# A change to a kernel

A Trainium2 kernel in raw Bass. Each change is traced through the code before it is run; then its result is given, and at the end why.

## The inputs

From the reference program:

~~~python
D_MODEL = 1024
BATCH = 1
SEQ = 256
DEPTH = 2
N_HEADS = 8
QK_NOPE_DIM = 128
QK_ROPE_DIM = 64
QK_DIM = QK_NOPE_DIM + QK_ROPE_DIM
V_HEAD_DIM = 128
Q_LORA_RANK = 384
KV_LORA_RANK = 256
ROPE_THETA = 10000.0
Q_BLOCK = 128
POOL_WINDOWS = (2, 4, 8, 16)
N_POOL_GROUPS = 4
POOL_GROUP_DIM = 128
POOL_DIM = N_POOL_GROUPS * POOL_GROUP_DIM
N_BRANCHES = 2
IN_DIM = POOL_DIM + Q_LORA_RANK + KV_LORA_RANK + QK_ROPE_DIM + N_BRANCHES * D_MODEL
SPLIT_POINTS = (POOL_DIM,
                POOL_DIM + Q_LORA_RANK,
                POOL_DIM + Q_LORA_RANK + KV_LORA_RANK,
                POOL_DIM + Q_LORA_RANK + KV_LORA_RANK + QK_ROPE_DIM)
D_FF = 2816
NORM_EPS = 1e-6
kernel_name = "macaron_gated_pool_mla_trunk"
_drawn_inputs = setup_inputs
def setup_inputs(seed: int = 0) -> dict:
    key = jax.random.key(seed)
    ks = jax.random.split(key, 24)
    f32 = jnp.float32
    def w(k, shape, fan_in):
        return jax.random.normal(k, shape, f32) * (fan_in ** -0.5)
    def gain(k, shape):
        return 1.0 + 0.02 * jax.random.normal(k, shape, f32)
    L, D = DEPTH, D_MODEL
    offsets = jax.random.randint(ks[1], (BATCH, 1), 0, 4096, dtype=jnp.int32)
    positions = offsets + jnp.arange(SEQ, dtype=jnp.int32)[None, :]
    return {
        "x": jax.random.normal(ks[0], (BATCH, SEQ, D), f32),
        "positions": positions,
        "norm_ffn1": gain(ks[2], (L, D)),
        "ffn1_up": w(ks[3], (L, D, 2 * D_FF), D),
        "ffn1_down": w(ks[4], (L, D_FF, D), D_FF),
        "norm_mix": gain(ks[5], (L, D)),
        "w_in": w(ks[6], (L, D, IN_DIM), D),
        "b_gate": 0.02 * jax.random.normal(ks[7], (L, N_BRANCHES * D), f32),
        "pool_maps": w(ks[8], (L, N_POOL_GROUPS, POOL_GROUP_DIM, POOL_GROUP_DIM), POOL_GROUP_DIM),
        "pool_scale": 1.0 + 0.1 * jax.random.normal(ks[9], (L, POOL_DIM), f32),
        "w_pool_proj": w(ks[10], (L, POOL_DIM, D), POOL_DIM),
        "q_latent_norm": gain(ks[11], (L, Q_LORA_RANK)),
        "w_uq": w(ks[12], (L, Q_LORA_RANK, N_HEADS * QK_DIM), Q_LORA_RANK),
        "kv_latent_norm": gain(ks[13], (L, KV_LORA_RANK)),
        "w_ukv": w(ks[14], (L, KV_LORA_RANK, N_HEADS * (QK_NOPE_DIM + V_HEAD_DIM)), KV_LORA_RANK),
        "w_attn_proj": w(ks[15], (L, N_HEADS * V_HEAD_DIM, D), N_HEADS * V_HEAD_DIM),
        "w_out": w(ks[16], (L, D, D), D),
        "norm_ffn2": gain(ks[17], (L, D)),
        "ffn2_up": w(ks[18], (L, D, 2 * D_FF), D),
        "ffn2_down": w(ks[19], (L, D_FF, D), D_FF),
        "final_norm": gain(ks[20], (D,)),
    }
def setup_inputs(seed=0):
    import zlib
    import numpy as np
    out = dict(_drawn_inputs(seed))
    spreads = {}
    factors = {'norm_ffn1': 4.667,
     'norm_mix': 4.07,
     'b_gate': 8.0,
     'q_latent_norm': 8.0,
     'kv_latent_norm': 8.0,
     'norm_ffn2': 5.67,
     'final_norm': 2.956}
    for name, (base, spread) in spreads.items():
        noise = np.random.default_rng([zlib.crc32(name.encode()), seed]).standard_normal(out[name].shape)
        drawn = base * np.exp(spread * noise) if base else spread * noise
        out[name] = __import__('jax').numpy.asarray(drawn.astype(out[name].dtype))
    for name, factor in factors.items():
        out[name] = (out[name] * factor).astype(out[name].dtype)
    return out
~~~

## The kernel

This version passes the check below. Parts that the changes do not touch are left out, as marked.

~~~python
import numpy as np
from contextlib import ExitStack
import concourse.bass as bass
from concourse import mybir
F32 = mybir.dt.float32
F32R = mybir.dt.float32r
I32 = mybir.dt.int32
ACT = mybir.ActivationFunctionType
ALU = mybir.AluOpType
AX = mybir.AxisListType
P = 128
S, D, DEPTH = 256, 1024, 2
TB = S // P
KD = D // P
HEADS, NOPE, ROPE, VD = 8, 128, 64, 128
QK = NOPE + ROPE
QR, KVR = 384, 256
WINDOWS = (2, 4, 8, 16)
PG = len(WINDOWS)
# ... lines 20 to 22 left out
EPS = 1e-6
THETA = 10000.0
SCALE = float(QK) ** -0.5
MASKED = -1e30
CH = 256
# ... lines 28 to 33 stand in the diff
C_POOL, C_Q, C_KV, C_GATE = 0, POOL, POOL + QR, POOL + QR + KVR + ROPE
KVW = KVR + ROPE
FFN_GROUPS = 3 * NCH
M_Q, M_KV, M_POOL, M_G0, M_G1, M_G2, M_MAPS, M_G3 = 0, 2, 4, 6, 8, 10, 12, 13
# ... lines 38 to 41 left out
MIX_GROUPS = M_WO + 4
MIX0 = FFN_GROUPS
FFN2_0 = FFN_GROUPS + MIX_GROUPS
GROUPS = 2 * FFN_GROUPS + MIX_GROUPS
# ... lines 46 to 55 left out
NORM_T_BANK = ((6, 7), (0, 2))
MERGE_T_BANK = ((6, 7), (3, 1))
def shape_constants():
    ident = np.eye(P, dtype=np.float32)
# ... lines 60 to 69 left out
    half = ROPE // 2
    freq = np.float32(THETA) ** (-np.arange(0, ROPE, 2, dtype=np.float32) / np.float32(ROPE))
    freq = freq.astype(np.float32)
    quarter = np.float32(np.pi / 2)
# ... lines 74 to 85 left out
class Event:
    def __init__(self, sem, per_layer, first=0):
        self.sem, self.per_layer, self.first = sem, per_layer, first
    def upto(self, layer, n):
        return layer * self.per_layer + (n + self.first)
def trunk(nc, x_in, positions, gains, ffn1_up, ffn1_down, w_in, b_gate, pool_maps, pool_scale,
          w_pool_proj, q_latent_norm, w_uq, kv_latent_norm, w_ukv, w_attn_proj, w_out,
          ffn2_up, ffn2_down, c_ident, c_causal, c_window, c_inv_count, c_rotary, out):
    with ExitStack() as ctx:
        def sb(name, shape, dt=F32):
            return ctx.enter_context(nc.sbuf_tensor(name, shape, dt))
        def sem(name):
            return ctx.enter_context(nc.semaphore(name))
        def event(name, per_layer, first=0):
            return Event(sem(name), per_layer, first)
        x = sb("x", [P, TB, D])
        xs = sb("xs", [P, TB, D])
        raw = sb("raw", [P, RING, GROUP])
        w_hi = sb("w_hi", [P, RING, GROUP], F32R)
        w_lo = sb("w_lo", [P, RING, GROUP], F32R)
        xT = sb("xT", [P, 2, KD, S], F32R)
        pair1 = sb("pair1", [P, 2, KD, S], F32R)
        small_T = sb("small_T", [P, 2, 4 * S], F32R)
# ... lines 109 to 114 left out
        ident = sb("ident", [P, P])
# ... lines 116 to 118 left out
        gain = sb("gain", [P, D])
# ... lines 120 to 123 left out
        stat = sb("stat", [P, 32])
        psum = ctx.enter_context(nc.psum_tensor("psum", [P, 8, N512], F32))
# ... lines 126 to 141 left out
        NSQ, NMS, NRS = 0, 2, 4
        LSQ, LMS, LRS = 6, 10, 14
        SMX, SNM, SSUM, SINV = 18, 22, 26, 28
        stat2 = sb("stat2", [P, 2, 16])
        half_neg, neg_one = sb("half_neg", [P, 2]), sb("neg_one", [P, 4])
# ... lines 147 to 154 left out
        causal_f = turns[:, 0:P]
        window_f = gates[:, 1, 2 * S:8 * S]
        square_junk = scores[:, :, :].rearrange("p a n -> p (a n)")[:, 0:D]
# ... lines 158 to 173 stand in the diff
        normed = [event(f"normed{h}", 3 * TB, TB) for h in range(2)]
        norm_tr = event("norm_tr", 3 * QUARTERS, QUARTERS)
        norm_hi = event("norm_hi", 3 * QUARTERS, QUARTERS)
        norm_lo = event("norm_lo", 3 * QUARTERS, QUARTERS)
        sq_done = event("sq_done", 3 * TB)
        ms_done = event("ms_done", 3 * TB)
        rstd_done = event("rstd_done", 3 * TB)
        gu_done = event("gu_done", 2 * NCH)
# ... lines 182 to 186 left out
        y_done = event("y_done", 3 + 2 + 3)
# ... lines 188 to 209 left out
        ups, downs = (ffn1_up, ffn2_up), (ffn1_down, ffn2_down)
        def blk(t):
            return slice(t * P, (t + 1) * P)
        def flat(v, i):
            return v[:, i].rearrange("p a n -> p (a n)")
        def products(eng, L, ev, i, t, g):
            if t == 0:
                eng.wait_ge(ev.sem, ev.upto(L, i + 1))
            else:
                eng.wait_ge(w_used.sem, w_used.upto(L, g + 1))
        def quarter(s, h, t):
            return QUARTERS * (s - 1) + TB * h + t + 1
        def normed_count(s, t):
            return TB * (s - 1) + t + 1
        def half(h):
            return slice(h * N512, (h + 1) * N512)
        def part_count(p, part):
            return PART_ORDER.index((p, part)) + 1
        def y_ready(eng, L, s, h, t):
            n = TB * h + t
            if s != 2:
                g = FFN_GROUPS if s == 1 else GROUPS
                if n == 3:
                    eng.wait_ge(w_used.sem, w_used.upto(L, g))
# ... lines 234 to 239 left out
        def tr_view(bank):
            return psum[:, bank, :].rearrange("p (k n) -> p k n", k=4)
# ... lines 242 to 273 left out
        def split_pieces(m):
# ... lines 275 to 284 left out
            def src(a, b):
# ... lines 286 to 293 left out
        def _(sp):
            def load(L, q, r, src, dst=None):
# ... lines 296 to 298 left out
                sp.wait_ge(w_lo_done.sem, w_lo_done.upto(L, RING * q + r + 1 - RING))
                sp.sem_inc(loads_begun, 1)
                sp.dma_start(dst, src).then_inc(raw_landed[r], 16)
            def load_up(L, f, q, r, j, a):
                src = ups[f][L, a * 4 * P:(a + 1) * 4 * P, :].rearrange("(k p) (u n) -> p k u n", p=P, u=2)
                dst = raw[:, r, :].rearrange("p (k u n) -> p k u n", k=4, u=2)
                load(L, q, r, src[:, :, 0, bass.ds(j * CH, CH)], dst[:, :, 0, :])
# ... lines 306 to 330 stand in the diff
                return pool.dma_start(dst, src.to_broadcast(list(dst.shape))).then_inc(landed, 16)
# ... lines 332 to 338 stand in the diff
                    pool.dma_start(pos_col_i[:, :], positions.rearrange("b (t p) -> p (b t)", p=P)).then_inc(pos_landed, 16)
                pool.dma_start(causal_f, c_causal).then_inc(const_landed, 16)
                pool.dma_start(window_f, c_window).then_inc(const_landed, 16)
# ... lines 342 to 344 left out
            def rsqrt(dst, src, width, done):
                return pool.tensor_tensor(dst, src, half_neg[:, 0:width], ALU.pow).then_inc(done.sem, 1)
            def norm_rsqrt(L, s):
                for t in range(TB):
                    pool.wait_ge(ms_done.sem, ms_done.upto(L, TB * s + t + 1))
                    rsqrt(stat[:, NRS + t:NRS + t + 1], stat[:, NMS + t:NMS + t + 1], 1, rstd_done)
# ... lines 351 to 362 left out
            def rotary_angles():
# ... lines 364 to 371 left out
                pool.wait_ge(ident_landed, 16)
# ... lines 373 to 386 left out
            def normalise(L, p):
                row, st = scores[:, p % 2, :], stat2[:, p % 2, :]
                pool.wait_ge(exp_done.sem, exp_done.upto(L, p + 1))
                pool.tensor_tensor(st[:, 12:16], st[:, 8:12], neg_one[:, :], ALU.pow).then_inc(inv_done.sem, 1)
# ... lines 391 to 395 left out
            def gained(h, t):
                pool.tensor_tensor(xs[:, t, half(h)], x[:, t, half(h)], gain[:, half(h)],
                                   ALU.mult).then_inc(normed[h].sem, 1)
            def second_half(L, s):
                pool.wait_ge(gain_landed, (L * 3 + s) * 16)
                for t in range(TB):
                    pool.wait_ge(x_ready.sem, x_ready.upto(L, quarter(s, 1, t)))
                    gained(1, t)
            def next_gain(L, s):
                for h in range(2):
                    pool.wait_ge(normed[h].sem, normed[h].upto(L, normed_count(s, TB - 1)))
                broadcast(gain[:, :], gains[bass.ds(L * 3 + s + 1, 1), :], gain_landed)
            pool.wait_ge(exponent_set, 2)
            def rest(L):
# ... lines 410 to 417 left out
                for i in range(2):
                    pool.wait_ge(lat_ms.sem, lat_ms.upto(L, i + 1))
                    rs = stat[:, LRS + 2 * i:LRS + 2 * i + 2]
                    rsqrt(rs, stat[:, LMS + 2 * i:LMS + 2 * i + 2], 2, lat_rstd)
                    pool.wait_ge(lat_rstd.sem, lat_rstd.upto(L, i + 1))
                    pool.tensor_tensor(rs, rs, stat[:, NRS:NRS + TB], ALU.mult).then_inc(lat_scale.sem, 1)
                for p in range(PAIRS):
                    normalise(L, p)
# ... lines 426 to 455 stand in the diff
                else:
                    r = m - MIX_GROUPS
                    split(L, FFN2_0 // RING, r, None, UPS[r] + 1)
            def high(L, after, n, dst, src, done):
                act.wait_ge(after.sem, after.upto(L, n))
                act.activation(dst, src, ACT.Copy).then_inc(done.sem, 1)
            def squares(L, s):
                for t in range(TB):
                    act.wait_ge(x_ready.sem, x_ready.upto(L, quarter(s, 1, t)))
                    if t:
# ... lines 466 to 475 stand in the diff
                if isinstance(j, int) and j == 0:
                    act.wait_ge(rstd_done.sem, rstd_done.upto(L, 2 * TB * f + TB))
                for t in range(TB):
                    products(act, L, gu_done, f * NCH + j, t, gu_group(f, j))
                    act.activation(silu_sb[:, t, :], psum[:, GU_BANK + t, 0:CH], ACT.Silu,
                                   scale=rstd(t)).then_inc(silu_done.sem, 1)
            def hidden(L, f, j):
                high(L, hid_tr, f * NCH + j + 1, small_T[:, 0, hid_cols(j)], psum[:, TR_BANK, :], hid_hi)
            def ffn(L, f):
                q0 = f * FFN2_0 // RING
# ... lines 486 to 488 left out
                with nc.scalar.Fori(1, NCH - 1) as j:
# ... lines 490 to 493 left out
                    split(L, q0 + j + 1, 0, None, u0 + j + 2)
                j = NCH - 1
                split(L, q0 + j, 1, None, (f + 1) * UPS[1])
                hidden(L, f, j - 1)
                split(L, q0 + j, 2, None, u2 + UPS[2])
# ... lines 499 to 504 stand in the diff
                    src = psum[:, 2 + part, :]
                    if part == QRO:
                        high(L, rope_done, p + 1, flat(pair(p, part), 0), src, part_hi)
                        continue
                    if part == VV and p >= 2:
                        act.wait_ge(pv_done.sem, pv_done.upto(L, p - 1))
                    part_products(act, L, p, part)
                    act.activation(flat(pair(p, part), 0), src, ACT.Copy).then_inc(part_hi.sem, 1)
            def softmax(L, p):
# ... lines 514 to 516 left out
                for i, (cols, bank) in enumerate(zip(ROWS, (6, 6, 7, 7))):
                    n = cols.stop - cols.start
                    src = psum[:, bank, (i % 2) * n:(i % 2 + 1) * n]
# ... lines 520 to 531 left out
            def latent_squares(L, i):
                done, m, bank, dst, n = ((q_done, M_Q, 4, qlat_s, QR), (kv_done, M_KV, 2, kvlat_s, KVR))[i]
                for t in range(TB):
                    products(act, L, done, 0, t, MIX0 + m + 1)
                    act.wait_ge(rstd_done.sem, rstd_done.upto(L, TB + t + 1))
                    c = LSQ + 2 * i + t
                    act.activation(dst[:, t, 0:n], psum[:, bank + t, 0:n], ACT.Square, scale=rstd(t),
                                   accum_out=stat[:, c:c + 1]).then_inc(lat_sq.sem, 1)
# ... lines 540 to 543 left out
            def mixer(L):
# ... lines 545 to 551 left out
                for t in range(TB):
                    products(act, L, xp_done, 0, t, MIX0 + M_POOL + 1)
                    act.activation(xpt[:, 0, t, :], psum[:, 6 + t, :], ACT.Copy, scale=rstd(t)).then_inc(xp_hi.sem, 1)
# ... lines 555 to 615 left out
                split_mix(L, 33)
                split_mix(L, 34)
                norm(L, 2, 0)
            def merge_norm(L, h):
# ... lines 620 to 637 stand in the diff
                norm(L, 1, 0)
                split_mix(L, 2)
                norm(L, 1, 1)
                squares(L, 1)
                mixer(L)
                split(L, FFN2_0 // RING, 2, None, UPS[2] + 1)
                norm(L, 2, 1)
# ... lines 645 to 651 stand in the diff
                return dve.scalar_tensor_tensor(out=dst, in0=a, scalar=c, in1=b, op0=ALU.mult, op1=ALU.add)
            def times(dst, a, b):
                return dve.tensor_tensor(dst, a, b, ALU.mult)
            def minus(dst, a, b):
                return dve.tensor_tensor(dst, a, b, ALU.subtract)
            def split(L, q, r, m=None):
                dve.wait_ge(w_hi_done.sem, w_hi_done.upto(L, RING * q + r + 1))
                for dst, src in split_pieces(m):
                    last = minus(dst(w_lo[:, r, :]), src(raw[:, r, :]), dst(w_hi[:, r, :].bitcast(F32)))
                last.then_inc(w_lo_done.sem, 1)
# ... lines 662 to 666 left out
            def low(L, high_done, n, dst, src, hi, done):
                dve.wait_ge(high_done.sem, high_done.upto(L, n))
                minus(dst, src, hi.bitcast(F32)).then_inc(done.sem, 1)
            def update(L, s, h, t):
                y_ready(dve, L, s, h, t)
                bank = 2 * t + h
                mul_add(x[:, t, half(h)], psum[:, bank, :], 1.0 if s == 2 else 0.5,
                        x[:, t, half(h)]).then_inc(x_ready.sem, 1)
                if h == 0:
                    dve.wait_ge(x_ready.sem, x_ready.upto(L, quarter(s, h, t)))
                    gained(t)
            def gained(t):
                times(xs[:, t, half(0)], x[:, t, half(0)], gain[:, half(0)]).then_inc(normed[0].sem, 1)
            def mean_squares(L, s):
                for t in range(TB):
                    dve.wait_ge(sq_done.sem, sq_done.upto(L, TB * s + t + 1))
                    dve.tensor_scalar(stat[:, NMS + t:NMS + t + 1], stat[:, NSQ + t:NSQ + t + 1], 1.0 / D, EPS,
                                      ALU.mult, ALU.add).then_inc(ms_done.sem, 1)
            def norm_low(L, s, h, t):
                low(L, norm_hi, quarter(s, h, t), xT[:, 1, 4 * h:4 * h + 4, blk(t)],
                    tr_view(NORM_T_BANK[h][t]), xT[:, 0, 4 * h:4 * h + 4, blk(t)], norm_lo)
            def rstd(t):
                return stat[:, NRS + t:NRS + t + 1]
            def into_mixer(L):
                dve.wait_ge(gain_landed, (L * 3 + 1) * 16)
# ... lines 692 to 695 left out
                norm_low(L, 1, 0, 1)
                update(L, 1, 1, 1)
                split_mix(L, 1)
                norm_low(L, 1, 1, 0)
# ... lines 700 to 705 stand in the diff
                update(L, 2, 0, 1)
                split_mix(L, 33)
                split_mix(L, 34)
                norm_low(L, 2, 0, 0)
# ... lines 710 to 716 left out
            def hidden_product(L, f, j):
                for t in range(TB):
                    n = (f * NCH + j) * TB + t + 1
                    dve.wait_ge(silu_done.sem, silu_done.upto(L, n))
                    dve.scalar_tensor_tensor(out=act_sb[:, t, :], in0=psum[:, GU_BANK + t, CH:2 * CH], scalar=rstd(t),
                                             in1=silu_sb[:, t, :], op0=ALU.mult, op1=ALU.mult).then_inc(act_done.sem, 1)
# ... lines 723 to 725 left out
            def ffn(L, f):
                q0 = f * FFN2_0 // RING
# ... lines 728 to 735 left out
                j = NCH - 1
                split(L, q0 + j, 1)
                hidden(L, f, j - 1)
                split(L, q0 + j, 2)
# ... lines 740 to 745 stand in the diff
                    g = gates[:, t, c * N512:(c + 1) * N512]
                    dve.wait_ge(bias_landed, (L + 1) * 16 * TB)
                    products(dve, L, gate_done, c, t, MIX0 + (M_G0, M_G1, M_G2, M_G3)[c] + 1)
                    mul_add(g, psum[:, t, :], rstd(t), g).then_inc(gate_biased.sem, 1)
            def latent_norm(L, i):
                bank, dst, n, g0 = ((4, qlat_s, QR, 0), (2, kvlat_s, KVR, QR))[i]
# ... lines 752 to 759 left out
            def latent_mean_squares(L, i):
                n = (QR, KVR)[i]
                dve.wait_ge(lat_sq.sem, lat_sq.upto(L, 2 * i + 2))
                dve.tensor_scalar(stat[:, LMS + 2 * i:LMS + 2 * i + 2], stat[:, LSQ + 2 * i:LSQ + 2 * i + 2],
                                  1.0 / n, EPS, ALU.mult, ALU.add).then_inc(lat_ms.sem, 1)
            def rotate_key(L):
# ... lines 766 to 776 left out
                for i in range(2):
                    dve.tensor_tensor(kvlat_s[:, :, KVR + i * ROPE:KVR + (i + 1) * ROPE], rot_a, rot_b,
                                      ALU.add).then_inc(krot_step.sem, 1)
# ... lines 780 to 784 left out
            def pool_scale_rows(L, i):
                products(dve, L, pool_done, 0, i, MIX0 + M_MAPS)
                src = banks(6)
# ... lines 788 to 792 left out
                else:
                    scale = pscale[:, bass.ds(L, 1), :].rearrange("p l g -> p (l g)")
# ... lines 795 to 801 left out
            def operands(L, p, which):
                for part in which:
                    src = psum[:, 2 + part, :]
# ... lines 805 to 838 left out
            def mixer(L):
# ... lines 840 to 915 left out
                merge_low(L, 0, 1)
                gate_b(L, 1)
                merge_low(L, 1, 0)
# ... lines 919 to 954 stand in the diff
                nc.tensor.matmul(dst, a_hi, b_hi, start=first, stop=False)
                nc.tensor.matmul(dst, a_hi, b_lo, start=False, stop=False)
                return nc.tensor.matmul(dst, a_lo, b_hi, start=False, stop=last)
            def wait(ev, L, n):
                pe.wait_ge(ev.sem, ev.upto(L, n))
            def weights(L, q, r):
                wait(w_lo_done, L, RING * q + r + 1)
                return w_hi[:, r, :], w_lo[:, r, :]
            def mix_weights(L, m):
                return weights(L, (MIX0 + m) // RING, m % RING)
            def tiles(dst, src, count, done=None):
                for k in range(count):
                    last = nc.tensor.transpose(dst[:, k * P:(k + 1) * P], src[:, k * P:(k + 1) * P], ident[:, :])
                if done is not None:
                    last.then_inc(done.sem, 1)
                return last
            def turn_norm(L, s, h, t):
                wait(normed[h], L, normed_count(s, t))
                tiles(psum[:, NORM_T_BANK[h][t], :], xs[:, t, half(h)], 4, norm_tr)
# ... lines 974 to 987 stand in the diff
                                      first=(a == 0 and k == 0), last=(a == halves - 1 and k == 3))
# ... lines 989 to 1004 stand in the diff
                    for k in range(KCH):
                        last = nc.tensor.transpose(psum[:, TR_BANK, k * S + t * P:k * S + (t + 1) * P],
                                                   act_sb[:, t, k * P:(k + 1) * P], ident[:, :])
                last.then_inc(hid_tr.sem, 1)
            def down(L, f, q, r, j, between=None):
                hi, lo = weights(L, q, r)
# ... lines 1011 to 1017 stand in the diff
                    for k in range(KCH):
                        cols = slice(k * D + n * N512, k * D + (n + 1) * N512)
                        tile = slice(at + k * S + t * P, at + k * S + (t + 1) * P)
                        last = passes(psum[:, 2 * t + n, :], small_T[:, 0, tile], small_T[:, 1, tile],
                                      hi[:, cols], lo[:, cols], first=(first and k == 0),
                                      last=(final and k == KCH - 1))
                    if final and i < 3:
                        last.then_inc(y_done.sem, 1)
                last.then_inc(w_used.sem, 1)
# ... lines 1027 to 1038 stand in the diff
                    w = weights(L, q0 + j - 1, 2)
                    project(w, N512, gu, 0, xT, 2,
                            before=lambda t: wait(act_done, L, (f * NCH + j - 1) * TB + t + 1))
                    turn_hidden(L, f, j - 1)
# ... lines 1043 to 1047 left out
                def turn_next(i):
                    if i == 3:
                        turn_norm(L, 2 * f + 1, 0, 0)
                chunk(1)
# ... lines 1052 to 1059 stand in the diff
            def pair_queries(L, p):
                hi, lo = mix_weights(L, M_PAIR + 2 * p)
                for part, tile0 in ((QN, 0), (QRO, 2)):
                    free(L, p, part)
# ... lines 1064 to 1070 left out
                last.then_inc(w_used.sem, 1)
            def pair_keys(L, p):
# ... lines 1073 to 1088 left out
                last.then_inc(w_used.sem, 1)
            def pair_scores(L, p):
                wait(part_lo, L, part_count(p, KN))
                if p:
                    wait(exp_done, L, p)
                else:
                    wait(pool_scaled, L, 2)
# ... lines 1096 to 1105 left out
            def turn_probs(L, p):
                wait(prob_done, L, p + 1)
                if p:
                    wait(o_lo, L, p)
# ... lines 1110 to 1116 left out
            def pair_values(L, p):
                wait(prob_lo, L, p + 1)
                wait(part_lo, L, part_count(p, VV))
                v = pair(p, VV)
                for i in range(2):
# ... lines 1122 to 1124 left out
                    late = slice(2 * S + i * P, 2 * S + (i + 1) * P)
# ... lines 1126 to 1128 left out
            def latent(L, i):
                bank, src = ((4, qlat_s), (2, kvlat_s))[i]
# ... lines 1131 to 1135 left out
            def window_sums(L):
                wait(xp_lo, L, TB)
                for g in range(PG):
                    dst = psum[:, 6 + g // 2, (g % 2) * S:(g % 2 + 1) * S]
                    c = slice(g * P, (g + 1) * P)
                    early, late = window[:, g * S:(g + 1) * S], window[:, PG * S + g * P:PG * S + (g + 1) * P]
# ... lines 1142 to 1160 left out
            def mixer(L):
# ... lines 1162 to 1170 left out
                wait(rotary_ready, L, 1)
# ... lines 1172 to 1175 left out
                wait(lat_lo, L, 2 * TB)
# ... lines 1177 to 1183 left out
                wait(gate_biased, L, 4 * TB)
# ... lines 1185 to 1192 left out
                wait(part_lo, L, part_count(3, QRO))
                wait(pool_lo, L, 2)
# ... lines 1195 to 1198 left out
                wait(part_lo, L, part_count(3, VV))
# ... lines 1200 to 1202 left out
                wait(a_gated, L, TB)
                wait(o_lo, L, 2)
# ... lines 1205 to 1207 left out
                wait(a_gated, L, 2 * TB)
                project(w, N512, (4, 5), 0, oT, 2)
                w = mix_weights(L, M_AP + 2)
                wait(o_lo, L, PAIRS)
                project(w, N512, (2, 3), 1, oT, 2, b_done)
                project(mix_weights(L, M_AP + 3), N512, (4, 5), 1, oT, 2, b_done,
                        before=lambda t: turn_merged(L, 0, 0) if t else None)
                turn_merged(L, 0, 1)
                def merged_first(t):
                    if t:
                        turn_merged(L, 1, 0)
                    wait(mrg_lo, L, t + 1)
# ... lines 1220 to 1223 left out
                project(w, N512, (0, 2), 1, xT, 2, y_done, before=lambda t: wait(mrg_lo, L, TB + t + 1))
                project(mix_weights(L, M_WO + 2), N512, (1, 3), 0, xT, 2)
                project(mix_weights(L, M_WO + 3), N512, (1, 3), 1, xT, 2, y_done,
# ... lines 1227 to 1236 stand in the diff
_CONSTANTS = ("c_ident", "c_causal", "c_window", "c_inv_count", "c_rotary")
_INS = ("ffn1_up", "ffn1_down", "w_in", "b_gate", "pool_maps", "pool_scale", "w_pool_proj", "q_latent_norm",
        "w_uq", "kv_latent_norm", "w_ukv", "w_attn_proj", "w_out", "ffn2_up", "ffn2_down")
# ... lines 1240 to 1254 left out
~~~

## The check

Each version is built for the chip and then run in the instruction-level simulator with its race detector on. The run must end, and the outputs must be finite and agree with the reference within bounds. A version can fail by a data race, a semaphore race, a deadlock, NaN or inf, wrong values, a read of memory that it has not written, or a refusal by the build. The simulator fills memory that was never written with NaN and refuses most reads of bytes that still belong to an earlier tile.

## Change 1, to the kernel above

~~~diff
--- before.py
+++ after.py
@@ -28,6 +28,7 @@
 NCH = FF // CH
 KCH = CH // P
 GROUP = 2048
+WARM = 12
 RING = 3
 N512 = 512
 PAIRS = HEADS // 2
@@ -158,16 +159,20 @@
         ROWS = (slice(0, S), slice(S, 2 * S), slice(2 * S, 2 * S + P), slice(2 * S + P, 3 * S))
         loads_begun = sem("loads_begun")
         raw_landed = [sem(f"raw_landed{i}") for i in range(RING)]
-        x_landed = [sem(f"x_landed{t}") for t in range(TB)]
-        ident_landed, gain0_landed = sem("ident_landed"), sem("gain0_landed")
+        first_landed = [[sem(f"first_landed{a}{k}") for k in range(4)] for a in range(2)]
+        x_landed = [[sem(f"x_landed{h}{t}") for t in range(TB)] for h in range(2)]
+        ident_landed, gain0_landed = sem("ident_landed"), [sem(f"gain0_landed{h}") for h in range(2)]
+        warm_set = sem("warm_set")
+        first_hi, first_lo = sem("first_hi"), sem("first_lo")
+        final_x, final_sq, final_part = sem("final_x"), sem("final_sq"), sem("final_part")
+        final_ms, final_rstd, final_gained = sem("final_ms"), sem("final_rstd"), sem("final_gained")
         const_landed, out_landed = sem("const_landed"), sem("out_landed")
         gain_landed, latg_landed, bias_landed = sem("gain_landed"), sem("latg_landed"), sem("bias_landed")
         w_hi_done = event("w_hi_done", GROUPS)
         w_lo_done = event("w_lo_done", GROUPS, RING)
-        w_lo_half = event("w_lo_half", 1)
         w_used = event("w_used", GROUPS, RING)
         exponent_set, pos_landed = sem("exponent_set"), sem("pos_landed")
-        out_rows = sem("out_rows")
+        out_rows = [sem(f"out_rows{h}") for h in range(2)]
         rot_step, rotary_ready = sem("rot_step"), event("rotary_ready", 1)
         QUARTERS = 2 * TB
         x_ready = event("x_ready", 3 * QUARTERS, QUARTERS)
@@ -306,25 +311,36 @@
                 sp.dma_start(dst[:, :, 1, :], src[:, :, 1, bass.ds(j * CH, CH)]).then_inc(raw_landed[r], 16)
             def load_down(L, f, q, r, j):
                 load(L, q, r, downs[f][L, bass.ds(j * CH, CH), :].rearrange("(k p) n -> p k n", p=P))
+            def load_first(a):
+                src = ups[0][0, a * 4 * P:(a + 1) * 4 * P, :].rearrange("(k p) (u n) -> p k u n", p=P, u=2)
+                dst = raw[:, a, :].rearrange("p (k u n) -> p k u n", k=4, u=2)
+                for k in range(4):
+                    sp.dma_start(dst[:, k], src[:, k, :, 0:CH]).then_inc(first_landed[a][k], 16)
             def ffn(L, f):
                 q0 = f * FFN2_0 // RING
-                load_up(L, f, q0, 0, 0, 0)
-                load_up(L, f, q0, 1, 0, 1)
+                if L == 0 and f == 0:
+                    load_first(0)
+                    load_first(1)
+                else:
+                    load_up(L, f, q0, 0, 0, 0)
+                    load_up(L, f, q0, 1, 0, 1)
                 with nc.sync.Fori(1, NCH) as j:
                     load_up(L, f, q0 + j - 1, 2, j, 0)
                     load_up(L, f, q0 + j, 0, j, 1)
                     load_down(L, f, q0 + j, 1, j - 1)
                 load_down(L, f, q0 + NCH - 1, 2, NCH - 1)
-            with nc.sync.Fori(0, DEPTH) as L:
+            sp.dma_start(ident[:, :], c_ident).then_inc(ident_landed, 16)
+            for L in range(DEPTH):
                 ffn(L, 0)
                 for m in range(MIX_GROUPS):
                     load(L, (MIX0 + m) // RING, m % RING, mix_source(m, L))
                 ffn(L, 1)
             out_v = out.rearrange("b (t p) d -> p (b t) d", p=P)
             for t in range(TB):
-                sp.wait_ge(out_rows, t + 1)
-                sp.dma_start(out_v[:, t], xs[:, t, :]).then_inc(out_landed, 16)
-            sp.wait_ge(out_landed, 16 * TB)
+                for h in range(2):
+                    sp.wait_ge(out_rows[h], t + 1)
+                    sp.dma_start(out_v[:, t, half(h)], xs[:, t, half(h)]).then_inc(out_landed, 16)
+            sp.wait_ge(out_landed, 16 * TB * 2)
         @block.gpsimd
         def _(pool):
             def broadcast(dst, src, landed):
@@ -332,7 +348,7 @@
             pool.memset(half_neg[:, :], -0.5).then_inc(exponent_set, 1)
             pool.memset(neg_one[:, :], -1.0).then_inc(exponent_set, 1)
             def load_tables():
-                pool.wait_ge(raw_landed[1], 32)
+                pool.wait_ge(first_landed[1][3], 16)
                 pool.dma_start(rotary, c_rotary).then_inc(pos_landed, 16)
                 pool.dma_start(pos_row_i, positions[0:1, :].to_broadcast([P, S])).then_inc(pos_landed, 16)
                 with nc.allow_non_contiguous_dma(reason="256 positions"):
@@ -426,30 +442,44 @@
                 second_half(L, 2)
                 next_gain(L, 2)
                 norm_rsqrt(L, 2)
-                second_half(L, 3)
-            pool.wait_ge(gain0_landed, 16)
+            def last_rows():
+                for t in range(TB):
+                    pool.wait_ge(final_ms, t + 1)
+                    pool.tensor_tensor(stat[:, NRS + t:NRS + t + 1], stat[:, NMS + t:NMS + t + 1], half_neg[:, 0:1],
+                                       ALU.pow).then_inc(final_rstd, 1)
+                    if t == 0:
+                        pool.wait_ge(final_x, 3)
+                        pool.tensor_tensor(xs[:, 1, half(0)], x[:, 1, half(0)], gain[:, half(0)],
+                                           ALU.mult).then_inc(final_gained, 1)
+            pool.wait_ge(gain0_landed[1], 16)
             for t in range(TB):
-                pool.wait_ge(x_landed[t], 16)
-                gained(0, t)
+                pool.wait_ge(x_landed[1][t], 16)
+                gained(1, t)
             pool.sem_inc(x_ready.sem, QUARTERS)
-            for t in range(TB):
-                gained(1, t)
             load_tables()
             norm_rsqrt(0, 0)
             rotary_angles()
             assert step[0] == ROT_STEPS, step[0]
-            with nc.gpsimd.Fori(0, DEPTH) as L:
+            for L in range(DEPTH):
                 rest(L)
-                norm_rsqrt(L, 3)
+                if L < DEPTH - 1:
+                    second_half(L, 3)
+                    norm_rsqrt(L, 3)
+                else:
+                    last_rows()
         @block.scalar
         def _(act):
             def split(L, q, r, m=None, twos=0):
                 per_layer = GROUPS // RING + 2 * UPS[r]
-                act.wait_ge(raw_landed[r], (L * per_layer + q + 1 + twos) * 16)
+                act.wait_ge(raw_landed[r], (L * per_layer + q + 1 + twos - (2 if r < 2 else 0)) * 16)
                 act.wait_ge(w_used.sem, w_used.upto(L, RING * q + r + 1 - RING))
                 for dst, src in split_pieces(m):
                     last = act.activation(dst(w_hi[:, r, :]), src(raw[:, r, :]), ACT.Copy)
                 last.then_inc(w_hi_done.sem, 1)
+            def first_split(a, k):
+                act.wait_ge(first_landed[a][k], 16)
+                piece = slice(k * N512, (k + 1) * N512)
+                act.activation(w_hi[:, a, piece], raw[:, a, piece], ACT.Copy).then_inc(first_hi, 1)
             def split_mix(L, m):
                 if m < MIX_GROUPS:
                     split(L, (MIX0 + m) // RING, m % RING, m, UPS[m % RING])
@@ -466,10 +496,12 @@
                         act.wait_ge(sq_done.sem, sq_done.upto(L, TB * s + t))
                     act.activation(square_junk, x[:, t, :], ACT.Square,
                                    accum_out=stat[:, NSQ + t:NSQ + t + 1]).then_inc(sq_done.sem, 1)
+            def norm_one(L, s, h, t):
+                high(L, norm_tr, quarter(s, h, t), xT[:, 0, 4 * h:4 * h + 4, blk(t)],
+                     tr_view(NORM_T_BANK[h][t]), norm_hi)
             def norm(L, s, h):
                 for t in range(TB):
-                    high(L, norm_tr, quarter(s, h, t), xT[:, 0, 4 * h:4 * h + 4, blk(t)],
-                         tr_view(NORM_T_BANK[h][t]), norm_hi)
+                    norm_one(L, s, h, t)
             def rstd(t):
                 return stat[:, NRS + t:NRS + t + 1]
             def silu(L, f, j):
@@ -499,6 +531,8 @@
                 silu(L, f, j)
                 if f == 0:
                     split_mix(L, 0)
+                elif L < DEPTH - 1:
+                    split(L + 1, 0, 0, None, 1)
                 hidden(L, f, j)
             def operands(L, p, which):
                 for part in which:
@@ -620,18 +654,30 @@
                 for t in range(TB):
                     high(L, mrg_tr, TB * h + t + 1, xT[:, 0, 4 * h:4 * h + 4, blk(t)],
                          tr_view(MERGE_T_BANK[h][t]), mrg_hi)
-            act.dma_start(ident[:, :], c_ident).then_inc(ident_landed, 16)
-            act.dma_start(x[:, 0, :], x_in[0, blk(0), :]).then_inc(x_landed[0], 16)
-            act.dma_start(gain[:, :], gains[0:1, :].to_broadcast([P, D])).then_inc(gain0_landed, 16)
-            act.dma_start(x[:, 1, :], x_in[0, blk(1), :]).then_inc(x_landed[1], 16)
+            for h in range(2):
+                act.dma_start(x[:, 0, half(h)], x_in[0, blk(0), half(h)]).then_inc(x_landed[h][0], 16)
+                act.dma_start(gain[:, half(h)], gains[0:1, half(h)].to_broadcast([P, N512])).then_inc(gain0_landed[h], 16)
+                act.dma_start(x[:, 1, half(h)], x_in[0, blk(1), half(h)]).then_inc(x_landed[h][1], 16)
             act.wait_ge(exponent_set, 1)
             act.activation(table_junk[:, :], half_neg[:, 0:1], ACT.Silu)
-            with nc.scalar.Fori(0, DEPTH) as L:
-                split(L, 0, 0, None, 1)
-                norm(L, 0, 0)
-                split(L, 0, 1, None, 1)
+            for L in range(DEPTH):
+                if L == 0:
+                    first_split(0, 0)
+                    norm_one(L, 0, 0, 0)
+                    first_split(0, 1)
+                    norm_one(L, 0, 0, 1)
+                    first_split(0, 2)
+                    first_split(0, 3)
+                    norm_one(L, 0, 1, 0)
+                    first_split(1, 0)
+                    norm_one(L, 0, 1, 1)
+                    for k in range(1, 4):
+                        first_split(1, k)
+                else:
+                    split(L, 0, 1, None, 1)
+                    norm(L, 0, 0)
+                    norm(L, 0, 1)
                 squares(L, 0)
-                norm(L, 0, 1)
                 split(L, 0, 2, None, 1)
                 ffn(L, 0)
                 split_mix(L, 1)
@@ -645,7 +691,16 @@
                 squares(L, 2)
                 act.activation(table_junk[:, :], half_neg[:, 0:1], ACT.Silu)
                 ffn(L, 1)
-            squares(DEPTH, 0)
+            for t in range(TB):
+                for h in range(2):
+                    act.wait_ge(final_x, 2 * t + h + 1)
+                    if t or h:
+                        act.wait_ge(final_sq, 2 * t + h)
+                    act.activation(square_junk[:, half(h)], x[:, t, half(h)], ACT.Square,
+                                   accum_out=stat[:, NSQ + 2 * t + h:NSQ + 2 * t + h + 1]).then_inc(final_sq, 1)
+            act.wait_ge(final_rstd, TB)
+            act.wait_ge(final_gained, 1)
+            act.activation(xs[:, 1, half(0)], xs[:, 1, half(0)], ACT.Copy, scale=rstd(1)).then_inc(out_rows[0], 1)
         @block.vector
         def _(dve):
             def mul_add(dst, a, c, b):
@@ -700,6 +755,76 @@
                 norm_low(L, 1, 1, 1)
                 split_mix(L, 2)
                 mean_squares(L, 1)
+            def into_ffn1(L):
+                dve.wait_ge(gain_landed, L * 3 * 16)
+                update(L - 1, 3, 0, 0)
+                update(L - 1, 3, 0, 1)
+                norm_low(L, 0, 0, 0)
+                update(L - 1, 3, 1, 0)
+                norm_low(L, 0, 0, 1)
+                update(L - 1, 3, 1, 1)
+                split(L, 0, 1)
+                norm_low(L, 0, 1, 0)
+                norm_low(L, 0, 1, 1)
+                mean_squares(L, 0)
+                split(L, 0, 2)
+            def first_split(a, k):
+                dve.wait_ge(first_hi, 4 * a + k + 1)
+                piece = slice(k * N512, (k + 1) * N512)
+                last = minus(w_lo[:, a, piece], raw[:, a, piece], w_hi[:, a, piece].bitcast(F32))
+                if k < 3:
+                    last.then_inc(first_lo, 1)
+                else:
+                    last.then_inc(w_lo_done.sem, 1)
+            def begin():
+                dve.memset(small_T[:, 0, 0:5 * P].bitcast(F32), 0.0).then_inc(warm_set, 1)
+                dve.sem_inc(w_lo_done.sem, RING)
+                dve.wait_ge(gain0_landed[0], 16)
+                dve.wait_ge(x_landed[0][0], 16)
+                gained(0)
+                first_split(0, 0)
+                dve.wait_ge(x_landed[0][1], 16)
+                gained(1)
+                norm_low(0, 0, 0, 0)
+                first_split(0, 1)
+                norm_low(0, 0, 0, 1)
+                first_split(0, 2)
+                first_split(0, 3)
+                norm_low(0, 0, 1, 0)
+                first_split(1, 0)
+                norm_low(0, 0, 1, 1)
+                for k in range(1, 4):
+                    first_split(1, k)
+                mean_squares(0, 0)
+                split(0, 0, 2)
+            def last_rows():
+                dve.wait_ge(gain_landed, DEPTH * 3 * 16)
+                for t in range(TB):
+                    for h in range(2):
+                        n = 2 * t + h
+                        if n < 3:
+                            dve.wait_ge(y_done.sem, y_done.upto(DEPTH - 1, 5 + n + 1))
+                        else:
+                            dve.wait_ge(w_used.sem, w_used.upto(DEPTH - 1, GROUPS))
+                        mul_add(x[:, t, half(h)], psum[:, 2 * t + h, :], 0.5, x[:, t, half(h)]).then_inc(final_x, 1)
+                    if t == 0:
+                        final_mean(0)
+                for h in range(2):
+                    final_scale(0, h)
+                    if h == 0:
+                        final_mean(1)
+                final_scale(1, 1)
+            def final_mean(t):
+                part, ms = stat[:, LMS + t:LMS + t + 1], stat[:, NMS + t:NMS + t + 1]
+                dve.wait_ge(final_sq, 2 * t + 2)
+                dve.tensor_scalar(part, stat[:, NSQ + 2 * t:NSQ + 2 * t + 1], 1.0 / D, EPS,
+                                  ALU.mult, ALU.add).then_inc(final_part, 1)
+                dve.wait_ge(final_part, t + 1)
+                mul_add(ms, stat[:, NSQ + 2 * t + 1:NSQ + 2 * t + 2], 1.0 / D, part).then_inc(final_ms, 1)
+            def final_scale(t, h):
+                dve.wait_ge(final_rstd, t + 1)
+                dve.scalar_tensor_tensor(out=xs[:, t, half(h)], in0=x[:, t, half(h)], scalar=rstd(t),
+                                         in1=gain[:, half(h)], op0=ALU.mult, op1=ALU.mult).then_inc(out_rows[h], 1)
             def into_ffn2(L):
                 dve.wait_ge(gain_landed, (L * 3 + 2) * 16)
                 update(L, 2, 0, 0)
@@ -740,6 +865,8 @@
                 hidden_product(L, f, j)
                 if f == 0:
                     split_mix(L, 0)
+                elif L < DEPTH - 1:
+                    split(L + 1, 0, 0)
                 hidden(L, f, j)
             def gate(L, c):
                 for t in range(TB):
@@ -919,36 +1046,17 @@
                 split_mix(L, 31)
                 merge_low(L, 1, 1)
                 split_mix(L, 32)
-            dve.sem_inc(w_lo_done.sem, 1)
-            dve.wait_ge(x_landed[0], 16)
-            dve.sem_inc(w_lo_done.sem, RING - 1)
-            with nc.vector.Fori(0, DEPTH) as L:
-                dve.wait_ge(w_hi_done.sem, w_hi_done.upto(L, 1))
-                early, late = slice(0, GROUP // 2), slice(GROUP // 2, GROUP)
-                minus(w_lo[:, 0, early], raw[:, 0, early], w_hi[:, 0, early].bitcast(F32)).then_inc(w_lo_half.sem, 1)
-                norm_low(L, 0, 0, 0)
-                minus(w_lo[:, 0, late], raw[:, 0, late], w_hi[:, 0, late].bitcast(F32)).then_inc(w_lo_done.sem, 1)
-                norm_low(L, 0, 0, 1)
-                split(L, 0, 1)
-                mean_squares(L, 0)
-                norm_low(L, 0, 1, 0)
-                norm_low(L, 0, 1, 1)
-                split(L, 0, 2)
+            for L in range(DEPTH):
+                if L == 0:
+                    begin()
+                else:
+                    into_ffn1(L)
                 ffn(L, 0)
                 into_mixer(L)
                 mixer(L)
                 into_ffn2(L)
                 ffn(L, 1)
-                dve.wait_ge(gain_landed, (L * 3 + 3) * 16)
-                for h in range(2):
-                    for t in range(TB):
-                        update(L, 3, h, t)
-            mean_squares(DEPTH, 0)
-            dve.wait_ge(normed[1].sem, normed[1].upto(DEPTH, normed_count(0, TB - 1)))
-            dve.wait_ge(norm_tr.sem, norm_tr.upto(DEPTH, quarter(0, 0, TB - 1)))
-            for t in range(TB):
-                dve.wait_ge(rstd_done.sem, rstd_done.upto(DEPTH, t + 1))
-                dve.tensor_scalar(xs[:, t, :], xs[:, t, :], rstd(t), None, ALU.mult).then_inc(out_rows, 1)
+            last_rows()
         @block.tensor
         def _(pe):
             def passes(dst, a_hi, a_lo, b_hi, b_lo, first, last):
@@ -974,14 +1082,14 @@
             def turn_merged(L, h, t):
                 wait(merged, L, TB * h + t + 1)
                 tiles(psum[:, MERGE_T_BANK[h][t], :], xs[:, t, half(h)], 4, mrg_tr)
-            def project(w, width, bank, a, stat_T, halves, done=None, before=None, halfway=None):
+            def project(w, width, bank, a, stat_T, halves, done=None, before=None, piece=None):
                 hi, lo = w
                 for t in range(TB):
                     if before is not None:
                         before(t)
                     for k in range(4):
-                        if halfway is not None and t == 0 and k == 2:
-                            halfway()
+                        if piece is not None and t == 0:
+                            piece(k)
                         cols = slice(k * width, (k + 1) * width)
                         last = passes(psum[:, bank[t], 0:width], stat_T[:, 0, 4 * a + k, blk(t)],
                                       stat_T[:, 1, 4 * a + k, blk(t)], hi[:, cols], lo[:, cols],
@@ -989,16 +1097,16 @@
                     if t == 0 and done is not None:
                         last.then_inc(done.sem, 1)
                 last.then_inc(w_used.sem, 1)
-            def first_product(L, s, w0, w1, width, bank, done, halfway=None):
+            def first_product(L, s, w0, w1, width, bank, done, piece=(None, None)):
                 def first_half(t):
                     if t == 1:
                         turn_norm(L, s, 1, 0)
                     wait(norm_lo, L, quarter(s, 0, t))
                 w = w0()
-                project(w, width, bank, 0, xT, 2, before=first_half, halfway=halfway)
+                project(w, width, bank, 0, xT, 2, before=first_half, piece=piece[0])
                 turn_norm(L, s, 1, 1)
                 w = w1()
-                project(w, width, bank, 1, xT, 2, done, before=lambda t: wait(norm_lo, L, quarter(s, 1, t)))
+                project(w, width, bank, 1, xT, 2, done, before=lambda t: wait(norm_lo, L, quarter(s, 1, t)), piece=piece[1])
             def turn_hidden(L, f, j):
                 for t in range(TB):
                     wait(act_done, L, (f * NCH + j) * TB + t + 1)
@@ -1011,7 +1119,7 @@
                 at = hid_cols(j).start
                 wait(hid_lo, L, f * NCH + j + 1)
                 first, final = isinstance(j, int) and j == 0, isinstance(j, int) and j == NCH - 1
-                order = [(t, n) for n in range(2) for t in range(TB)] if final else [(t, n) for t in range(TB) for n in range(2)]
+                order = [(t, n) for n in range(2) for t in range(TB)] if final and not (f and L == DEPTH - 1) else [(t, n) for t in range(TB) for n in range(2)]
                 for i, (t, n) in enumerate(order):
                     if i and between is not None:
                         between(i)
@@ -1027,12 +1135,18 @@
             def ffn(L, f):
                 q0 = f * FFN2_0 // RING
                 gu = (GU_BANK, GU_BANK + 1)
-                if f == 0:
-                    def first_weights():
-                        wait(w_lo_half, L, 1)
-                        return w_hi[:, 0, :], w_lo[:, 0, :]
-                    first_product(L, 0, first_weights, lambda: weights(L, 0, 1), N512, gu, gu_done,
-                                  halfway=lambda: weights(L, 0, 0))
+                if f == 0 and L == 0:
+                    def first_piece(a):
+                        def ready(k):
+                            if k < 3:
+                                pe.wait_ge(first_lo, 3 * a + k + 1)
+                            else:
+                                wait(w_lo_done, 0, a + 1)
+                        return ready
+                    first_product(L, 0, lambda: (w_hi[:, 0, :], w_lo[:, 0, :]), lambda: (w_hi[:, 1, :], w_lo[:, 1, :]),
+                                  N512, gu, gu_done, piece=(first_piece(0), first_piece(1)))
+                elif f == 0:
+                    first_product(L, 0, lambda: weights(L, 0, 0), lambda: weights(L, 0, 1), N512, gu, gu_done)
                 else:
                     first_product(L, 2, lambda: weights(L, q0, 0), lambda: weights(L, q0, 1), N512, gu, gu_done)
                 def chunk(j, between=None):
@@ -1052,8 +1166,11 @@
                 with nc.tensor.Fori(2, NCH - 1) as j:
                     chunk(j)
                 chunk(NCH - 1, turn_last)
-                down(L, f, q0 + NCH - 1, 2, NCH - 1, turn_next)
-                turn_norm(L, 2 * f + 1, 0, 1)
+                if f and L == DEPTH - 1:
+                    down(L, f, q0 + NCH - 1, 2, NCH - 1)
+                else:
+                    down(L, f, q0 + NCH - 1, 2, NCH - 1, turn_next)
+                    turn_norm(L, 2 * f + 1, 0, 1)
             def free(L, p, part):
                 if p:
                     wait(part_lo, L, part_count(p - 1, part))
@@ -1227,10 +1344,13 @@
                         before=lambda t: turn_norm(L, 2, 0, 0) if t else None)
                 turn_norm(L, 2, 0, 1)
             pe.sem_inc(w_used.sem, RING)
+            pe.wait_ge(warm_set, 1)
+            for _ in range(WARM):
+                nc.tensor.matmul(psum[:, 3, :], small_T[:, 0, 0:P], small_T[:, 0, P:5 * P], start=True, stop=True)
             pe.wait_ge(ident_landed, 16)
             for t in range(TB):
                 turn_norm(0, 0, 0, t)
-            with nc.tensor.Fori(0, DEPTH) as L:
+            for L in range(DEPTH):
                 ffn(L, 0)
                 mixer(L)
                 ffn(L, 1)
~~~

### Trace

1. Diff in order.
- `WARM = 12` is new. New semaphores are `first_landed`, split `x_landed`/`gain0_landed`, `warm_set`, `first_hi`, `first_lo`, the `final_*` set and split `out_rows`. `w_lo_half` goes.
- SP: `load_first` loads raw slots 0 and 1 in four pieces each; `ident` moves to SP; L is unrolled; output is stored by halves.
- Pool: the table wait moves; `gained(1, t)` only at the start; `last_rows` replaces the last `second_half`/`norm_rsqrt`.
- ACT: `split` subtracts 2 for r<2; adds `first_split`, `norm_one`, the early slot 0 split for L+1, and final squares into `stat[:, NSQ + 2 * t + h]`.
- DVE: `into_ffn1`, `begin`, `last_rows`, `final_mean`, `final_scale`.
- PE: `piece` hooks, t-major final `down`, no trailing turns in the last layer, warm matmuls into bank 3.

2. First loads. `dst[:, k]` is [P, 2, 256] and `src[:, k, :, 0:CH]` is [P, 2, 256], so the shapes match. Each piece covers columns k*512 to (k+1)*512, the same range as `piece` in both `first_split` functions. One DMA per semaphore, so a wait for 16 means landed. `load_first` skips `sem_inc(loads_begun, 1)`; no printed line waits on `loads_begun`, so a consumer would be in omitted lines and this stays open.

3. Do the later `raw_landed` counts agree? An up load gives two increments of 16. Layer 0 omits two DMAs on slot 0 and two on slot 1, never on slot 2. `- (2 if r < 2 else 0)` removes exactly those. For L=1 slot 0, `split(L + 1, 0, 0, None, 1)` wants per_layer + 2 - 2; the stream holds per_layer - 2 after layer 0 and +2 after the new load. Equal.

4. Opening handshake. `w_lo_done` gets 3 from `sem_inc`, 4 at `first_split(0, 3)`, 5 at `first_split(1, 3)`. PE asks `first_lo` 1, 2, 3, then `upto(0, 1)` = 4; for a=1 it asks 4, 5, 6, then 5. Counts match. `normed[0]` gets 1 and 2 from DVE, and PE asks t+1. `norm_hi` runs 1 to 4 in order 00, 01, 10, 11 on ACT and DVE alike. PE's turn of (1, 0) comes after its t=0 pass, which needs pieces 0 to 3 of slot 0; both ACT and DVE do those before waiting for (1, 0). No cycle.

5. Does `squares(0, 0)` read x half 0 before it lands? Pool's `sem_inc(x_ready.sem, QUARTERS)` follows only `x_landed[1]`. ACT has, however, already passed `norm_one(L, 0, 0, 0)` and `norm_one(L, 0, 0, 1)`, whose `norm_tr` follows `normed[0]`, which DVE gives after `x_landed[0][t]`. The chain closes it.

6. Warm matmuls. The memset covers `small_T[:, 0, 0:5 * P]`, 640 columns; the operands read 0:128 and 128:640. `warm_set` orders them. ACT's first write to `small_T` follows `hid_tr`, a later PE instruction. Bank 3 is next written by PE with a fresh start. The memset goes through `.bitcast(F32)` into an F32R tensor; the Trainium skill does not say whether a build wants another producer, a small residual risk.

7. Layer seam, L=1. `into_ffn1` updates in order 00, 01, 10, 11, raising `x_ready` to 16. Pool `second_half(0, 3)` asks 15 and 16; ACT `squares(1, 0)` asks 15 and 16. PE in layer 0 keeps n-major order, so `y_done` matches. ACT's slot 0 split asks for group 96 used, which `silu` of the last chunk has already seen through `products`. DVE does its slot 0 split before `hidden`, matching ACT. PE blocks on `turn_norm` before i=3, which needs only `update(0, 3, 0, 0)`. It flows.

8. Last down. Order is t0n0, t0n1, t1n0, t1n1 with `y_done` on the first three: layer-local 6, 7, 8. DVE asks `5 + n + 1` for n = 0, 1, 2 and `w_used` for n = 3. Bank `2 * t + h` agrees. `gain_landed` is asked at 96, six broadcasts. Correct.

9. The stat columns, by number. `NSQ, NMS, NRS = 0, 2, 4` is unchanged context. ACT's final squares write `NSQ + 2 * t + h`: columns 0, 1 for t=0 and 2, 3 for t=1. `final_mean(t)` writes `NMS + t`: column 2 for t=0, column 3 for t=1. Columns 2 and 3 therefore serve two purposes. Is each pair of accesses ordered?
- Column 2, DVE write then ACT write: `final_mean(0)` precedes the n=2 `mul_add` on DVE, whose `final_x` increment to 3 is what ACT waits for. Ordered.
- Column 2, Pool read of `stat[:, NMS + t:NMS + t + 1]` at t=0: Pool waits `final_ms` 1 only.
- Column 2, ACT accumulator write at t=1, h=0: ACT waits `final_x` 3 and `final_sq` 2 only.

10. Does anything make ACT's write wait for Pool's read? Pool signals that `pow` with `final_rstd`. DVE first waits for it in `final_scale`, after all four `final_x` increments. ACT waits for it only after its four squares. Between `final_ms` 1 and `final_x` 3 DVE waits only for PE's `y_done`; PE waits for nothing from Pool there. So Pool's read of column 2 and ACT's write of column 2 are unordered. In time Pool would usually read first, giving right numbers, but that is timing, not order. The overview states that engines synchronize only through semaphores.

11. Column 3: ACT writes it at `final_x` 4, DVE reads it after `final_sq` 4 and overwrites it in place, Pool reads after `final_ms` 2. Ordered. Part columns 10 and 11 have `final_part` between write and read.

12. Output. `out_rows[0]` gets t=0 from DVE and t=1 from ACT. ACT waits `final_rstd` 2, which follows `final_ms` 2, which DVE gives after `final_scale(0, 0)`; the order is fixed. `final_gained` covers Pool's write of `xs[:, 1, half(0)]`. SP's total of 64 matches four stores.

13. Weighing. Handshakes, counts and the layer seam hold as printed, and no deadlock was found. The one fault is column 2 of `stat`, written by ACT while Pool may still be reading it as the mean square of row block 0. It exists on every schedule as an unordered pair. The forecast is that the race detector reports it near the end of the run; the F32R memset and the unseen `loads_begun` consumer rank far below.

Verdict before the run: it fails with a data race (chance of passing: 7 in 100).

### Result

The version deadlocked.

~~~text
DeadlockException: Deadlock detected!
simulate(): machine quiescent with 45 timeline(s) still parked — deadlock:
  core 0 I-123: parked on SemWait { wait: SyncWait { sync_type: semaphore, id: 134, ant_name: Some("w_lo_done"), wait_mode: sem_ge_imm, wait_value: Some(36), wait_reg: None }, receive_overhead_ns: 0 }
  core 0 I-1778: parked on SemWait { wait: SyncWait { sync_type: semaphore, id: 133, ant_name: Some("w_hi_done"), wait_mode: sem_ge_imm, wait_value: Some(33), wait_reg: None }, receive_overhead_ns: 7 }
  core 0 I-3001: parked on SemWait { wait: SyncWait { sync_type: semaphore, id: 153, ant_name: Some("act_done"), wait_mode: sem_ge_imm, wait_value: Some(21), wait_reg: None }, receive_overhead_ns: 29 }
[cut]
~~~

## Trying a fix

ACT's `first_split` gives only `first_hi`, so groups 0 and 1 never raise `w_hi_done`, which later DVE waits still count. Wanting 33 for group 32, DVE therefore needs group 34 split. ACT, whose line is cut, has likely reached 32 with group 33 and sits in `hidden`, before group 34, waiting for PE's `hid_tr`. PE waits for `act_done` 21, which DVE gives after that split. SP's `w_lo_done` 36 (33 + 3) waits for group 32 too. A repair must supply one count per skipped group. Letting the k=3 pieces give and await `w_hi_done` ties each count to its write, as `w_lo_done` does. Steps 9 and 10 rightly find a second fault, column 2 of `stat`; the final squares move to `LSQ`.

~~~diff
--- before.py
+++ after.py
@@ -480,5 +480,6 @@
                 act.wait_ge(first_landed[a][k], 16)
                 piece = slice(k * N512, (k + 1) * N512)
-                act.activation(w_hi[:, a, piece], raw[:, a, piece], ACT.Copy).then_inc(first_hi, 1)
+                done = first_hi if k < 3 else w_hi_done.sem
+                act.activation(w_hi[:, a, piece], raw[:, a, piece], ACT.Copy).then_inc(done, 1)
             def split_mix(L, m):
                 if m < MIX_GROUPS:
@@ -698,5 +699,5 @@
                         act.wait_ge(final_sq, 2 * t + h)
                     act.activation(square_junk[:, half(h)], x[:, t, half(h)], ACT.Square,
-                                   accum_out=stat[:, NSQ + 2 * t + h:NSQ + 2 * t + h + 1]).then_inc(final_sq, 1)
+                                   accum_out=stat[:, LSQ + 2 * t + h:LSQ + 2 * t + h + 1]).then_inc(final_sq, 1)
             act.wait_ge(final_rstd, TB)
             act.wait_ge(final_gained, 1)
@@ -770,5 +771,8 @@
                 split(L, 0, 2)
             def first_split(a, k):
-                dve.wait_ge(first_hi, 4 * a + k + 1)
+                if k < 3:
+                    dve.wait_ge(first_hi, 3 * a + k + 1)
+                else:
+                    dve.wait_ge(w_hi_done.sem, a + 1)
                 piece = slice(k * N512, (k + 1) * N512)
                 last = minus(w_lo[:, a, piece], raw[:, a, piece], w_hi[:, a, piece].bitcast(F32))
@@ -818,8 +822,8 @@
                 part, ms = stat[:, LMS + t:LMS + t + 1], stat[:, NMS + t:NMS + t + 1]
                 dve.wait_ge(final_sq, 2 * t + 2)
-                dve.tensor_scalar(part, stat[:, NSQ + 2 * t:NSQ + 2 * t + 1], 1.0 / D, EPS,
+                dve.tensor_scalar(part, stat[:, LSQ + 2 * t:LSQ + 2 * t + 1], 1.0 / D, EPS,
                                   ALU.mult, ALU.add).then_inc(final_part, 1)
                 dve.wait_ge(final_part, t + 1)
-                mul_add(ms, stat[:, NSQ + 2 * t + 1:NSQ + 2 * t + 2], 1.0 / D, part).then_inc(final_ms, 1)
+                mul_add(ms, stat[:, LSQ + 2 * t + 1:LSQ + 2 * t + 2], 1.0 / D, part).then_inc(final_ms, 1)
             def final_scale(t, h):
                 dve.wait_ge(final_rstd, t + 1)
~~~

Groups 0 and 1 now give `w_hi_done` 1 and 2, so group 2 brings 3 and group 32 brings 33 without a later split. `first_hi` runs 1 to 6, matching the new waits. Columns 6 to 9 of `stat` hold latent squares that were consumed earlier in the layer, and columns 10 and 11 stay apart. The remaining risk lies in the layer seam and the output tail, which this run never reached, and in left-out lines. Chance of passing: 78 in 100.

The patched version passed the check.

The pass confirms that the two restored counts end the deadlock, and that the layer seam and output tail run to the end; the patched version was not run on a chip. The patch cures the fault and gives up no overlap. "A repair must supply one count per skipped group" is too strong: lowering DVE's `w_hi_done` waits by two would also do. The `LSQ` hunks were not tested alone, so the `stat` race is not proven by a run.

## Why change 1 failed

The rule is the code's semaphore arithmetic: a cumulative count has to include every group that its waits number. Before the change `split` handled groups 0 and 1 as well and ended with `last.then_inc(w_hi_done.sem, 1)`, so the counts agreed.

For `stat` the rule is that a read on one engine and a later write of the same bytes on another need a semaphore between them. The old `squares(DEPTH, 0)` wrote only columns 0 and 1, clear of `NMS`.

A chip would hang too: the Trainium skill's page "Debugging Trainium Hangs" names unsatisfiable semaphore waits as a usual cause.

The trace in hindsight. Step 4 missed the fault. It matched `w_lo_done` and `first_lo`, for which "Counts match" is true, and went on to `normed[0]` and `norm_hi`, but it never counted `w_hi_done`. The sign was in print: `split(0, 0, 2)` in `begin` waits for 3, while ACT's own slot 2 split then brings the count only to 1.

Step 13's claims that the handshakes and counts hold, and that column 2 is the one fault, fall with this. Step 7's "It flows" is false of change 1 for the same reason, though the first run did not get that far. At the seam DVE's `split(L + 1, 0, 0)` stands before `hidden` and wants two counts more than ACT's matching split gives. ACT gives the second of them in its slot 2 split, after `norm(L, 0, 0)`, which needs PE's `turn_norm`; PE reaches that only in `down`, which waits for `hid_lo` from that `hidden`. The patched version keeps the seam's code, and with the counts restored it passed. The build also took the memset that step 6 doubted.

The `stat` column 2 race of steps 9 and 10 follows from the printed waits, but it lies at the end of the run, behind the deadlock. Forecasting it as what the detector would report was wrong. The patched version removes it by moving the squares to columns 6 to 9, so no run showed it.

To carry over. When a special first-trip path replaces a common routine, list every semaphore the old routine incremented and recount each one against later cumulative waits. A shortfall may be hidden by run-ahead and hang only where one engine's order forbids getting that far ahead.
